# Conditioned transformer blocks with sparse, latent and forgetting attention, convolution, FFNs

A Trainium2 kernel in raw Bass, and a series of changes to it. Each change is traced through the code, then its result is given.

The kernel streams fp32 weight units through five raw SBUF buffers in the fixed sequence `order`. Most units are split into high and low float32r halves for three-pass TensorE matmuls, while the `ada` units yield modulation columns in `mod` straight from the raw buffer. `gbank` rotates over PSUM banks 0 to 2 and `mbank` over banks 3 to 6, bank 7 holds norm sums and attention outputs, and each `Bank` carries a `free` list of its last readers. `tmp()` rotates over four scratch slots with `tm_free`, and two square buffers `sqt` go with `sq_free`. `Eng.op` returns a semaphore token that other engines wait on, and deferred work sits in `later` until `flush()` or `tail` emits it.

## The inputs

The reference program's inputs, by name, type and shape:

~~~text
x: float32 [1, 256, 1024]
c: float32 [1, 1024]
w_ada: float32 [1, 1024, 6144]
b_ada: float32 [1, 6144]
attn_norm: float32 [1, 1024]
ffn_norm: float32 [1, 1024]
w_in: float32 [1, 1024, 5336]
nsa_q_norm: float32 [1, 128]
nsa_kc_norm: float32 [1, 128]
nsa_ks_norm: float32 [1, 128]
nsa_kw_norm: float32 [1, 128]
cmp_k_pe: float32 [1, 32, 128]
cmp_k_w1: float32 [1, 4096, 256]
cmp_k_w2: float32 [1, 256, 128]
cmp_v_pe: float32 [1, 32, 128]
cmp_v_w1: float32 [1, 4096, 256]
cmp_v_w2: float32 [1, 256, 128]
mla_cq_norm: float32 [1, 384]
mla_ckv_norm: float32 [1, 256]
w_uq: float32 [1, 384, 1536]
w_ukv: float32 [1, 256, 2048]
mla_q_norm: float32 [1, 192]
mla_k_norm: float32 [1, 192]
w_o: float32 [1, 1024, 1024]
w_up: float32 [1, 1024, 5632]
w_conv: float32 [1, 3, 5632]
b_conv: float32 [1, 5632]
w_down: float32 [1, 2816, 1024]
norm_mix_pre_2: float32 [2, 1024]
norm_mix_post_2: float32 [2, 1024]
norm_ffn_pre_2: float32 [2, 1024]
norm_ffn_post_2: float32 [2, 1024]
w_in_2: float32 [1, 1024, 3080]
b_forget_2: float32 [1, 8]
w_short_conv_2: float32 [1, 3, 512]
w_out_2: float32 [1, 1024, 1024]
w_pw1_2: float32 [1, 1024, 2048]
b_pw1_2: float32 [1, 2048]
w_dw_2: float32 [1, 31, 1024]
b_dw_2: float32 [1, 1024]
ln_g_2: float32 [1, 1024]
ln_b_2: float32 [1, 1024]
w_pw2_2: float32 [1, 1024, 1024]
b_pw2_2: float32 [1, 1024]
w_ffn_in_2: float32 [2, 1024, 5632]
w_ffn_out_2: float32 [2, 2816, 1024]
~~~

## The kernel

This version passes the check below. Parts that the changes do not touch are left out, as marked.

~~~python
from contextlib import ExitStack
import numpy as np
import concourse.bass as bass
from concourse import mybir
F32 = mybir.dt.float32
F32R = mybir.dt.float32r
ACT = mybir.ActivationFunctionType
ALU = mybir.AluOpType
AX = mybir.AxisListType.X
D, S = 1024, 256
NF = 22
NEG = -1e30
EPS = 1e-6
def _param_table():
    names = [("attn_norm", 8), ("ffn_norm", 8), ("b_ada", 48), ("c", 8), ("nsa_q_norm", 1), ("nsa_kc_norm", 1),
             ("nsa_ks_norm", 1), ("nsa_kw_norm", 1), ("q_sw", 1), ("ks_sw", 1), ("kw_sw", 1),
             ("cmp_k_pe", 32), ("cmp_v_pe", 32), ("mla_cq_norm", 3), ("mla_ckv_norm", 2),
             ("mq_nope", 1), ("mk_nope", 1), ("mq_rope", 1), ("mk_rope", 1), ("mq_rsw", 1), ("mk_rsw", 1),
             ("w_conv", 132), ("b_conv", 44), ("mix_pre", 16), ("mix_post", 16), ("ffn_pre", 16), ("ffn_post", 16),
             ("short", 12), ("b_pw1", 16), ("w_dw", 248), ("b_dw", 8), ("ln_g", 8), ("ln_b", 8), ("b_pw2", 8),
             ("b_forget", 8)]
    at, out = 0, {}
# ... lines 23 to 26 left out
PT_, NPAR = _param_table()
CT_ = {}
NCON = 0
# ... lines 30 to 34 left out
UNITS = {
# ... lines 36 to 44 left out
RAW = {"ada", "ck1", "ck2", "cv1", "cv2"}
class Eng:
    def __init__(self, e, sem):
        self.e, self.sem, self.n, self.seen = e, sem, 0, {}
    def wait(self, *toks):
        for t in toks:
            if t is None:
                continue
            if isinstance(t, list):
                self.wait(*t)
                continue
            sem, v = t
            if self.seen.get(sem.name, 0) < v:
                self.seen[sem.name] = v
                self.e.wait_ge(sem, v)
    def op(self, fn, *after):
        self.wait(*after)
        self.n += 1
        fn(self.e).then_inc(self.sem, 1)
        return (self.sem, self.n)
    def raw(self, fn, *after):
        self.wait(*after)
        fn(self.e)
    def dma(self, fn, sem, n, *after):
        self.wait(*after)
        fn(self.e).then_inc(sem, 16)
        return (sem, 16 * n)
class Bank:
    def __init__(self, t):
        self.t, self.free = t, []
def build(nc, ins, out):
    ctx = ExitStack()
    cnt = [0]
    def sb(shape, dt=F32, c=None, name=None):
        cnt[0] += 1
        return (c or ctx).enter_context(nc.sbuf_tensor(name or f"t{cnt[0]}", shape, dt))
    def sem(n):
        return ctx.enter_context(nc.semaphore(n))
    P, A, V, G, Y = (Eng(e, sem(n)) for e, n in ((nc.tensor, "s_pe"), (nc.scalar, "s_act"), (nc.vector, "s_dve"),
                                                 (nc.gpsimd, "s_pool"), (nc.sync, "s_sp")))
    def now():
        return [(E.sem, E.n) for E in (P, A, V, G)]
# ... lines 87 to 89 left out
    X = sb([128, 8, 256], name="X")
    t_par = Y.dma(lambda e: e.dma_start(par[:], ins["par"]), s_in[0], 1)
    def pc(name, i=0, n=1):
        a = PT_[name][0]
        return par[:, a + i:a + i + n]
    ones = sb([128, 128], name="ones")
    t_ones = V.op(lambda e: e.memset(ones[:], 1.0))
    def cc(name, a=0, b=None):
        o, k = CT_[name]
        return con[:, o + a:o + (k if b is None else b)]
    NR, NS = 5, 2
    rawt = [sb([128, 2048], name=f"raw{i}") for i in range(NR)]
    hit = [sb([128, 2048], F32R, name=f"whi{i}") for i in range(NS)]
    lot = [sb([128, 2048], F32R, name=f"wlo{i}") for i in range(NS)]
    s_w = [sem(f"s_w{i}") for i in range(NR)]
    order = []
    def seq(name, a=0, b=None):
        for i in range(a, len(UNITS[name]) if b is None else b):
            order.append((name, i))
    for i in range(4):
        seq("ada", 4 + i, 5 + i), seq("ada", i, i + 1)
        if i == 1:
            seq("win", 0, 1)
    seq("win", 1, 2)
    for i in range(6):
        seq("win", 2 + i, 3 + i)
    seq("ck1"), seq("ck2"), seq("cv1"), seq("cv2")
    seq("win", 10, 13), seq("win", 8, 10)
    seq("wg")
    seq("uq"), seq("ukv")
    for i in range(8):
        seq("win", 13 + i, 14 + i)
        seq("ada", 8 + i, 9 + i)
    for i in range(4):
        seq("wo", i, i + 1), seq("ada", 16 + i, 17 + i)
    seq("up")
    for i in range(4):
        seq("down", 3 * i, 3 * i + 2), seq("ada", 20 + i, 21 + i), seq("down", 3 * i + 2, 3 * i + 3)
    seq("win2"), seq("wf2"), seq("wout2"), seq("f0"), seq("g0")
    seq("pw1"), seq("pw2"), seq("f1"), seq("g1")
    off = {}
    for n, us in UNITS.items():
        o = 0
        for i, (nk, w) in enumerate(us):
            off[(n, i)] = (o, nk, w)
            o += 128 * nk * w
    raw_free = [[] for _ in range(NR)]
    split_free = [[] for _ in range(NS)]
    st = {"dma": 0, "split": 0, "nsplit": 0, "next": 0, "nrel": 0}
    slots = {}
    gone = set()
    def push_dma():
        i = st["dma"]
        if i >= len(order) or (i >= NR and i - NR not in gone):
            return
        st["dma"] += 1
# ... lines 146 to 150 left out
    def push_split():
# ... lines 152 to 166 left out
        for a, b in ((0, half * u["w"]), (half * u["w"], n)):
            h = A.op(lambda e: e.activation(hit[s][:, a:b], r[:, a:b], ACT.Copy), u["t"], *split_free[s])
            l = V.op(lambda e: e.tensor_tensor(lot[s][:, a:b], r[:, a:b], hit[s][:, a:b].bitcast(F32), ALU.subtract),
                     h, u["t"], *split_free[s])
# ... lines 171 to 175 left out
        push_dma()
    def take(name, ahead=2):
        i = st["next"]
        st["next"] += 1
        assert order[i][0] == name, (order[i], name)
        while st["split"] < st["dma"] and (
                st["split"] <= i or (st["nsplit"] - st["nrel"] < NS and st["split"] <= i + ahead)):
            push_split()
        u = slots[i]
        u["i"] = i
        return u
    def release(u, tok):
        if "s" in u:
            split_free[u["s"]] = [tok]
            st["nrel"] += 1
        else:
            raw_free[u["r"]] = [tok]
            gone.add(u["i"])
            push_dma()
            push_dma()
# ... lines 196 to 201 left out
    banks = [Bank(ctx.enter_context(nc.psum_tensor(f"ps{i}", [128, 512], F32))) for i in range(8)]
    gb, mb = banks[0:3], banks[3:8]
    rot = {"g": 0, "m": 0}
    def gbank():
        rot["g"] += 1
        return gb[rot["g"] % 3]
    def mbank():
        rot["m"] += 1
        return mb[rot["m"] % 4]
    PR = ((0, 0), (0, 1), (1, 0))
    class Act:
        def __init__(self, nch, c=None):
            self.h, self.l = sb([128, nch, 256], F32R, c), sb([128, nch, 256], F32R, c)
            self.tok = [None] * nch
            self.used = []
        def hl(self):
            return (self.h, self.l)
    def split_act(act, k, src, after, n=1):
        h = A.op(lambda e: e.activation(act.h[:, k:k + n, :], src, ACT.Copy), after, *act.used)
        l = V.op(lambda e: e.tensor_tensor(act.l[:, k:k + n, :], src, act.h[:, k:k + n, :].bitcast(F32), ALU.subtract),
# ... lines 222 to 224 left out
        return l
    def mm_fm(u, act, bank, col, first=True, k0=0, start=True, stop=True, last=True):
        P.wait(*bank.free) if first else None
        w, nk = u["w"], u["nk"]
        wt = (hit[u["s"]], lot[u["s"]])
        t = None
        fold = not (start and stop)
        for m in range(2):
            for kt in range(nk):
                P.wait(act.tok[k0 + kt], u["tok"][kt >= u["half"]])
                for j, (a, b) in enumerate(PR):
                    f = kt == 0 and j == 0 and (start and (m == 0 or not fold))
                    z = kt == nk - 1 and j == 2 and stop
                    lhs = wt[a][:, kt * w + col + m * 128:kt * w + col + m * 128 + 128]
                    rhs = act.hl()[b][:, k0 + kt, :]
                    dst = bank.t[:, m * 256:(m + 1) * 256]
                    fn = (lambda e, dst=dst, lhs=lhs, rhs=rhs, f=f, z=z:
                          e.matmul(dst, lhs, rhs, start=f, stop=z, skip_group_check=fold))
                    if m == 1 and kt == nk - 1 and j == 2:
                        t = P.op(fn)
                    else:
                        P.raw(fn)
        return t
    def mm_tm(u, act, bank, col, width):
        P.wait(*bank.free)
        w, nk = u["w"], u["nk"]
        wt = (hit[u["s"]], lot[u["s"]])
        for t in range(2):
            for kt in range(nk):
                P.wait(act.tok[kt], u["tok"][kt >= u["half"]])
                for j, (a, b) in enumerate(PR):
                    lhs = act.hl()[b][:, kt, t * 128:(t + 1) * 128]
# ... lines 257 to 265 left out
    H = Act(8)
# ... lines 267 to 273 left out
    tm_free = [[] for _ in range(4)]
    def tmp():
        cntr["tmp"] += 1
        i = cntr["tmp"] % 4
        return i, tm[i], tm_free[i]
    def v2(t):
        return t.rearrange("p (k t) -> p k t", t=256)
# ... lines 281 to 284 left out
        def __init__(self, n):
            self.bank, self.n, self.i, self.t = banks[7], n, 0, None
        def add(self, src, after, k=2, square=True):
            if square:
                cntr["sq"] += 1
                s = cntr["sq"] % 2
                sq = v2(sqt[s][:])[:, 0:k, :]
                t = A.op(lambda e: e.activation(sq, src, ACT.Square), after, *sq_free[s])
            else:
                sq, t = src, after
            P.wait(t)
            if self.i == 0:
                P.wait(*self.bank.free)
            for j in range(k):
                f, z = self.i == 0, self.i == self.n - 1
                self.i += 1
                fn = (lambda e, j=j, f=f, z=z: e.matmul(self.bank.t[:, 0:256], ones[:], sq[:, j, :], start=f, stop=z))
                if j == k - 1:
                    self.t = P.op(fn)
                else:
                    P.raw(fn, )
            if square:
                sq_free[s] = [self.t]
            return self.t
    def rstd_from(ps_ap, dim, after, n=256, eps=0):
        cntr["rst"] += 1
        s = cntr["rst"] % 2
        r = rst[s][:, 0:n]
        t1 = A.op(lambda e: e.activation(r, ps_ap, ACT.Ln, bias=epst[:, eps:eps + 1], scale=1.0 / dim),
                  after, t_eps, *rst_free[s])
        t2 = A.op(lambda e: e.activation(r, r, ACT.Exp, scale=-0.5), t1)
        return s, r, t1, t2
    def stat_of(src, src_toks):
        st_ = Stat(8)
        for k in range(0, 8, 2):
            st_.add(src[:, k:k + 2, :], [src_toks[k], src_toks[k + 1]])
        return st_
    def rms_parts(src, src_toks, gain, add, st_):
# ... lines 323 to 325 left out
        def lo(k, i, t, a, h):
            if add is None:
                fn = lambda e: e.tensor_tensor(H.l[:, k, :], t[:, 0:256], H.h[:, k, :].bitcast(F32), ALU.subtract)
            else:
# ... lines 330 to 332 left out
            H.tok[k] = [h, l]
            tm_free[i] = [l]
        def chunk(k):
            i, t, fr = tmp()
            a = V.op(lambda e: e.scalar_tensor_tensor(out=t[:, 0:256], in0=src[:, k, :], scalar=gain(k), in1=r,
                                                      op0=ALU.mult, op1=ALU.mult), t2, src_toks[k], g_tok[0], *fr)
            rst_free[s] = [a]
            if add is None:
                h = A.op(lambda e: e.activation(H.h[:, k, :], t[:, 0:256], ACT.Copy), a, *H.used)
            else:
                h = A.op(lambda e: e.activation(H.h[:, k, :], t[:, 0:256], ACT.Identity, bias=add(k)), a, *H.used)
            pend.append((k, i, t, a, h))
            if len(pend) > 2:
                lo(*pend.pop(0))
        def finish():
            while pend:
                lo(*pend.pop(0))
        return chunk, finish
    def rms_h(src, src_toks, gain, add=None, st_=None):
        chunk, finish = rms_parts(src, src_toks, gain, add, st_ or stat_of(src, src_toks))
        for k in range(8):
            chunk(k)
        finish()
    g_tok = [None]
    V.wait(t_par)
    A.wait(t_par)
    x_toks = [t_x] * 8
    cs = sb([128, 8], name="cs")
    mod = sb([128, 48], name="mod")
    gmod = sb([128, 16], name="gmod")
    ce = sb([128, 8], name="ce")
    a = A.op(lambda e: e.activation(ce[:], pc("c", 0, 8), ACT.Exp, scale=-1.0))
    a = V.op(lambda e: e.tensor_scalar(ce[:], ce[:], 1.0, None, ALU.add), a)
    a = V.op(lambda e: e.reciprocal(ce[:], ce[:]), a)
    t_cs = V.op(lambda e: e.tensor_tensor(cs[:], pc("c", 0, 8), ce[:], ALU.mult), a)
    mod_tok = [None] * 48
    later = []
    def flush():
        while later:
            later.pop(0)()
    def ada_on_pe(ui, x):
        u = take("ada", 0)
        r = rawt[u["r"]]
        b = gbank()
        P.wait(*b.free)
        P.wait(u["t"], t_cs)
        for kt in range(8):
            fn = lambda e: e.matmul(b.t[0:1, 0:256], cs[:, kt:kt + 1], r[:, kt * 256:kt * 256 + 256], start=kt == 0,
                                    stop=kt == 7)
            t = P.op(fn) if kt == 7 else P.raw(fn)
        release(u, t)
        c = A.op(lambda e: e.activation(x[0:1, 0:256], b.t[0:1, 0:256], ACT.Copy), t)
        b.free = [c]
        def turn():
            b = gbank()
            P.wait(*b.free)
            P.wait(c)
            P.raw(lambda e: e.matmul(b.t[:, 0:1], x[0:1, 0:128], ones[0:1, 0:1], start=True, stop=True))
            p = P.op(lambda e: e.matmul(b.t[:, 1:2], x[0:1, 128:256], ones[0:1, 0:1], start=True, stop=True))
            e_ = V.op(lambda e: e.tensor_tensor(mod[:, 2 * ui:2 * ui + 2], b.t[:, 0:2], pc("b_ada", 2 * ui, 2), ALU.add), p)
            b.free = [e_]
            mod_tok[2 * ui] = mod_tok[2 * ui + 1] = e_
        later.append(turn)
    def ada_unit(ui, ahead=2, own=None, fr0=None):
        u = take("ada", ahead)
        i, x, fr = tmp() if own is None else (None, own, fr0 or [])
        r = rawt[u["r"]]
        V.wait(u["t"], t_cs, *fr)
        t = [None, None]
        for kt in range(8):
            o = x[:, (kt % 2) * 256:(kt % 2) * 256 + 256]
            w = r[:, kt * 256:kt * 256 + 256]
            c1 = cs[:, kt:kt + 1]
            if kt < 2:
                t[kt] = V.op(lambda e: e.tensor_scalar(o, w, c1, None, ALU.mult))
            else:
                t[kt % 2] = V.op(lambda e: e.scalar_tensor_tensor(out=o, in0=w, scalar=c1, in1=o, op0=ALU.mult,
                                                                  op1=ALU.add), t[kt % 2])
        release(u, t[1])
        def sums():
            b = gbank()
            P.wait(*b.free)
            P.wait(t)
            for m in range(2):
                for j in range(2):
                    fn = lambda e: e.matmul(b.t[:, m:m + 1], x[:, j * 256 + m * 128:j * 256 + m * 128 + 128],
                                            ones[:, 0:1], start=j == 0, stop=j == 1)
                    if m == 1 and j == 1:
                        p = P.op(fn)
                    else:
                        P.raw(fn)
            if own is None:
                tm_free[i] = [p]
            elif fr0 is not None:
                fr0[:] = [p]
            e_ = V.op(lambda e: e.tensor_tensor(mod[:, 2 * ui:2 * ui + 2], b.t[:, 0:2], pc("b_ada", 2 * ui, 2), ALU.add), p)
            b.free = [e_]
            mod_tok[2 * ui] = mod_tok[2 * ui + 1] = e_
        later.append(sums)
    def win_part(u, b, k0, k1):
        if k0 == 0:
            P.wait(*b.free)
        wt = (hit[u["s"]], lot[u["s"]])
        for kt in range(k0, k1):
            P.wait(H.tok[kt], u["tok"][kt >= u["half"]])
            for m in range(2):
                for j, (a, c) in enumerate(PR):
# ... lines 440 to 445 left out
    def tail(j):
        later.pop(0)()
        later.pop(0)()
        g_tok[0] = V.op(lambda e: e.scalar_tensor_tensor(
            out=gmod[:, 2 * j:2 * j + 2], in0=mod[:, 8 + 2 * j:10 + 2 * j], scalar=1.0, in1=pc("attn_norm", 2 * j, 2),
            op0=ALU.add, op1=ALU.mult), mod_tok[9 + 2 * j])
        A.wait(mod_tok[2 * j])
        chunk(2 * j)
        chunk(2 * j + 1)
# ... lines 455 to 458 left out
    for j in range(4):
        ada_unit(4 + j, 0, sums[j][0])
        ada_on_pe(j, sums[j][1])
        if j == 0:
            A.wait(t_x)
            V.wait(t_x)
            chunk, finish = rms_parts(X, x_toks, lambda k: gmod[:, k:k + 1], lambda k: mod[:, k:k + 1],
                                      stat_of(X, x_toks))
        else:
            tail(j - 1)
        if j == 1:
            u0, b0 = take("win", 0), gbank()
    win_part(u0, b0, 0, 6)
    tail(3)
# ... lines 473 to 497 left out
    def make_tab(n, g, gs, c, s, *after):
        G.op(lambda e: e.tensor_scalar(tabs[n][0][:], cc(c), pc(g), None, ALU.mult), *after)
        tab_tok[n] = G.op(lambda e: e.tensor_scalar(tabs[n][1][:], cc(s), pc(gs), None, ALU.mult))
# ... lines 501 to 507 left out
    def bc2(t, n=2):
        return t.unsqueeze(1).to_broadcast([128, n, 256])
    def rope_pair(z, zs_ap, tab, dst, rr, toks):
        C, S_ = tabs[tab]
        n = z.shape[1]
        C, S_ = (C[:] if tab != "plain" else C), (S_[:] if tab != "plain" else S_)
# ... lines 514 to 527 left out
    def head_pair(bank, t, tab, dst, norm, done):
        i, zt, fr = tmp()
        zc = A.op(lambda e: e.activation(zt[:], bank.t[:], ACT.Copy), t, *fr)
        if norm:
            cntr["sq"] += 1
            s = cntr["sq"] % 2
            sq = sqt[s]
            tq = A.op(lambda e: e.activation(sq[:], bank.t[:], ACT.Square), t, *sq_free[s])
        bank.free = [zc] + ([tq] if norm else [])
        def second():
            rr = None
            pmb = mbank()
            ps = P.op(lambda e: e.matmul(pmb.t[:], cc("perm64"), zt[:], start=True, stop=True), zc, *pmb.free)
            if norm:
                smb = mbank()
                tp = P.op(lambda e: e.matmul(smb.t[:], ones[:], sq[:], start=True, stop=True), tq, *smb.free)
                sq_free[s] = [tp]
                ri, r, ta, tb = rstd_from(smb.t[:], 128, tp, 512)
                smb.free = [ta]
                rr = (v2(r), tb)
            t2, t4 = rope_pair(v2(zt[:]), v2(pmb.t[:]), tab, dst, rr, [ps, zc])
            pmb.free = [t2]
            tm_free[i] = [t4, ps]
            if norm:
                rst_free[ri] = [t4]
            done(t4)
        later.append(second)
    q_tok, k_tok, v_tok = [], {}, {}
    xc_tok = [None, None]
    t_xb = [None, None]
    def make_xb(kv, pe, tx):
        for g in range(2):
            for jj in range(2):
                src = xc[kv][:, g, 16 * jj:16 * jj + 240].rearrange("p (n r) -> p n r", r=16)
                dst = xb[kv][:, 16 * jj:16 * jj + 16, 15 * g:15 * g + 15].rearrange("p r n -> p n r")
                pb = pc(pe, 16 * jj, 16).unsqueeze(1).to_broadcast([128, 15, 16])
                t_xb[kv] = G.op(lambda e: e.tensor_tensor(dst, src, pb, ALU.add), tx)
    head_pair(b0, t0, "plain", xc[0][:], False, lambda t: make_xb(0, "cmp_k_pe", t))
    u = take("win")
    b = gbank()
    t = mm_fm(u, H, b, 0)
    release(u, t)
    for E in (V, A, P):
        E.wait(t_con)
    t_xcv = A.op(lambda e: e.activation(xc[1][:], v2(b.t[:]), ACT.Copy), t)
    b.free = [t_xcv]
    make_xb(1, "cmp_v_pe", t_xcv)
    flush()
    for i in range(6):
        u = take("win")
        b = gbank()
        t = mm_fm(u, H, b, 0)
        release(u, t)
        flush()
        if i < 4:
            head_pair(b, t, "q", q[:, 2 * i:2 * i + 2, :], True, lambda t: q_tok.extend([t, t]))
        else:
            n, dst = (("ks", ks), ("kw", kw))[i - 4]
            head_pair(b, t, n, dst[:], True, lambda t, n=n: k_tok.update({n: t}))
    flush()
    def sigmoid_mul(dst, z, e1, after):
        a = A.op(lambda e: e.activation(e1, z, ACT.Exp, scale=-1.0), after)
        a = V.op(lambda e: e.tensor_scalar(e1, e1, 1.0, None, ALU.add), a)
        a = V.op(lambda e: e.reciprocal(e1, e1), a)
        return V.op(lambda e: e.tensor_tensor(dst, z, e1, ALU.mult), a)
    t_kc = t_vc = None
    for kv, nm in enumerate(("ck", "cv")):
        b = gbank()
        P.wait(*b.free)
        P.wait(t_xb[kv])
        for ui in range(4):
            u = take(nm + "1")
            P.wait(u["t"])
            r = rawt[u["r"]]
            for j in range(8):
                jj = ui * 8 + j
                fn = lambda e: e.matmul(b.t[0:30, 0:256], xb[kv][:, jj, :], r[:, j * 256:j * 256 + 256],
                                        start=jj == 0, stop=jj == 31)
                if j == 7:
                    t = P.op(fn)
                else:
                    P.raw(fn)
            release(u, t)
            flush()
        zrow = hrow[kv]
        b2_ = mbank()
        tz = A.op(lambda e: e.activation(zrow[:], b.t[0:30, 0:256], ACT.Copy), t)
        b.free = [tz]
        P.wait(tz, *b2_.free)
        P.raw(lambda e: e.transpose(b2_.t[:, 0:30], zrow[:, 0:128], cc("ident")[0:30, 0:30]))
        t = P.op(lambda e: e.transpose(b2_.t[:, 32:62], zrow[:, 128:256], cc("ident")[0:30, 0:30]))
        z = b2_.t[:, 0:64].rearrange("p (m n) -> p m n", n=32)[:, :, 0:30]
        th = sigmoid_mul(hid[2 * kv][:], z, hid[2 * kv + 1][:], t)
        b2_.free = [th]
        u = take(nm + "2")
        r = rawt[u["r"]]
        b = gbank()
        P.wait(*b.free)
        P.wait(u["t"], th)
        if kv == 0:
            P.raw(lambda e, r=r, b=b: e.matmul(b.t[:, 0:30], r[:, 0:128], hid[0][:, 0, :], start=True, stop=False))
            t = P.op(lambda e, r=r, b=b: e.matmul(b.t[:, 0:30], r[:, 128:256], hid[0][:, 1, :], start=False, stop=True))
            release(u, t)
            cntr["sq"] += 1
            s = cntr["sq"] % 2
            tq = A.op(lambda e, b=b, s=s: e.activation(sqt[s][:, 0:30], b.t[:, 0:30], ACT.Square), t, *sq_free[s])
            smb = mbank()
            tp = P.op(lambda e, s=s, smb=smb: e.matmul(smb.t[:, 0:30], ones[:], sqt[s][:, 0:30], start=True, stop=True),
                      tq, *smb.free)
            sq_free[s] = [tp]
            ri, r_, ta, tb = rstd_from(smb.t[:, 0:30], 128, tp, 30)
            smb.free = [ta]
# ... lines 640 to 661 left out
    CK = sb([128, 6, 256], c=cp)
# ... lines 663 to 667 left out
    ckvn = Act(2, cp)
    cqn.used, ckvn.used = list(bar), list(bar)
    ck_tok = []
    for i in range(3):
        u = take("win")
        b = gbank()
        t = mm_fm(u, H, b, 0)
        release(u, t)
        tc = A.op(lambda e, b=b, i=i: e.activation(CK[:, 2 * i:2 * i + 2, :], v2(b.t[:]), ACT.Copy), t, *bar)
        b.free = [tc]
        ck_tok += [tc, tc]
        flush()
    def latent_norm(act, k0, n, gn, st_):
        ri, r, ta, tb = rstd_from(st_.bank.t[:, 0:256], 128 * n, st_.t)
        st_.bank.free = [ta]
        lat = []
        def lo(k, i, t, a, h):
            l = V.op(lambda e: e.tensor_tensor(act.l[:, k, :], t[:, 0:256], act.h[:, k, :].bitcast(F32), ALU.subtract),
                     h, a, *act.used)
            act.tok[k] = [h, l]
            tm_free[i] = [l]
        for k in range(n):
            i, t, fr = tmp()
            a = V.op(lambda e: e.scalar_tensor_tensor(out=t[:, 0:256], in0=CK[:, k0 + k, :], scalar=pc(gn, k), in1=r,
                                                      op0=ALU.mult, op1=ALU.mult), tb, *fr)
            h = A.op(lambda e: e.activation(act.h[:, k, :], t[:, 0:256], ACT.Copy), a, *act.used)
            lat.append((k, i, t, a, h))
            if len(lat) > 1:
                lo(*lat.pop(0))
        lo(*lat.pop(0))
        rst_free[ri] = [a]
    def latent_stat(k0, n):
        s_ = Stat(n)
        for k in range(n):
            s_.add(CK[:, k0 + k:k0 + k + 1, :], ck_tok[k0 + k], k=1)
        return s_
    for n, dst, act, k0, m, gn in (("vs", vs, cqn, 0, 3, "mla_cq_norm"), ("vw", vw, ckvn, 3, 2, "mla_ckv_norm")):
        u = take("win")
        b = gbank()
        t = mm_tm(u, H, b, 0, 256)
        release(u, t)
        v_tok[n] = A.op(lambda e: e.activation(dst[:], v2(b.t[:]), ACT.Copy), t)
        b.free = [v_tok[n]]
        latent_norm(act, k0, m, gn, latent_stat(k0, m))
        flush()
    u = take("wg")
    b = gbank()
    t = mm_tm(u, H, b, 0, 24)
    release(u, t)
# ... lines 717 to 719 left out
    t_gt = V.op(lambda e: e.reciprocal(gt[:], gtmp[:]), t1)
    flush()
    t_sqkr = A.op(lambda e: e.activation(sqkr[:], CK[:, 5, :], ACT.Square), ck_tok[5])
    pmb = mbank()
    ps = P.op(lambda e: e.matmul(pmb.t[:, 0:256], cc("perm32"), CK[:, 5, :], start=True, stop=True), ck_tok[5], *pmb.free)
    t2, t_krb = rope_pair(CK[:, 5:6, :], pmb.t[:, 0:256].unsqueeze(1), "mk", krb[:].unsqueeze(1), None, [ps])
    pmb.free = [t2]
    CR = mqr
    mq_tok, mqr_tok = [None] * 8, [None] * 8
    mk_tok, mkr_tok = [None] * 8, [None] * 8
    def mla_pair(nope, nope_tok_, rsq, ones2, t_r, gain, rope_part):
        cntr["sq"] += 1
        s = cntr["sq"] % 2
        tq = A.op(lambda e: e.activation(v2(sqt[s][:]), nope, ACT.Square), nope_tok_, *sq_free[s])
        smb = mbank()
        P.wait(*smb.free)
# ... lines 736 to 750 left out
    def staged(fn):
        pipe.append(fn)
        if len(pipe) > 1:
            pipe.pop(0)()
# ... lines 755 to 779 left out
        def rope_part(r, tb):
            V.op(lambda e: e.tensor_tensor(mqr[0:64, p_, :], mqr[0:64, p_, :], r[0:64, 0, :], ALU.mult), t4, tb)
            return V.op(lambda e: e.tensor_tensor(mqr[64:128, p_, :], mqr[64:128, p_, :], r[64:128, 1, :], ALU.mult))
# ... lines 783 to 785 left out
        def second():
            tn, tr = sec()
            for h in (2 * p_, 2 * p_ + 1):
                mq_tok[h], mqr_tok[h] = tn, tr
        return second
    def mk_pair(p_):
        def rope_part(r, tb):
            V.op(lambda e: e.tensor_tensor(mkr[0:64, 2 * p_, :], krb[0:64, :], r[0:64, 0, :], ALU.mult), t_krb, tb, t_mkr0)
            return V.op(lambda e: e.tensor_tensor(mkr[64:128, 2 * p_ + 1, :], krb[64:128, :], r[64:128, 1, :], ALU.mult))
        sec = mla_pair(mk[:, 2 * p_:2 * p_ + 2, :], knope_tok[p_], sqkr[:], ("ones_lo", "ones_lo"), t_sqkr,
                       "mk_nope", rope_part)
        def second():
            tn, tr = sec()
            for h in (2 * p_, 2 * p_ + 1):
                mk_tok[h], mkr_tok[h] = tn, tr
# ... lines 801 to 826 left out
    def soft_tiles(c, after):
        Pb[:] = [sb([128, 384], c=c) for _ in range(3)]
        PTb[:] = [sb([128, 384], c=c) for _ in range(2)]
        sm[:] = [sb([128, 8], c=c) for _ in range(3)]
        pb_free[:] = [list(after) for _ in range(3)]
        pt_free[:] = [list(after) for _ in range(2)]
    soft_tiles(cp2, after_cp)
    SB, TB, OB = [banks[3], banks[4]], [banks[5], banks[6]], banks[7]
    class Job:
        def __init__(self, lhs, rhs, deps, vals, vdep, scale, gate=None, mask=None, start=True, stop=True, cmp=0,
                     done=None):
            self.lhs, self.rhs, self.deps, self.vals, self.vdep = lhs, rhs, deps, vals, vdep
            self.scale, self.gate, self.mask, self.masktok = scale, gate, mask, None
            self.start, self.stop, self.cmp, self.done = start, stop, cmp, done
# ... lines 841 to 907 left out
    def stage_pv(j):
# ... lines 909 to 916 left out
        else:
            pt = PTb[j.n % 2]
            v0, v1 = j.vals
            P.raw(lambda e: e.matmul(OB.t[:, 0:256], v0, pt[:, 0:256], start=j.start, stop=True, skip_group_check=True))
            t = P.op(lambda e: e.matmul(OB.t[:, 128:256], v1, pt[:, 256:384], start=False, stop=j.stop,
                                        skip_group_check=True))
            pt_free[j.n % 2] = [t]
        if j.done:
            j.done(t)
    def run_jobs(jobs, fill, prep=None):
        for m, j in enumerate(jobs):
            j.m = m
        n = len(jobs)
        for i in range(-2, n + 1):
            if i + 2 < n:
                stage_scores(jobs[i + 2])
            if 0 <= i + 1 < n:
                stage_norm(jobs[i + 1])
            if 0 <= i < n:
                stage_turn(jobs[i])
            if i + 2 < n:
                stage_softmax(jobs[i + 2])
            if prep:
                prep(i + 4)
            if 0 <= i - 1:
                stage_pv(jobs[i - 1])
            if fill and i >= -1:
                f = fill.pop(0)
                if f:
                    f()
        while fill:
            f = fill.pop(0)
            if f:
                f()
# ... lines 951 to 956 left out
    gate_tok = [None] * 16
    def gate_unit(i):
        def f():
            u = take("win")
            b = gbank()
            t = mm_fm(u, H, b, 0)
            release(u, t)
            c = A.op(lambda e: e.activation(gates[:, 2 * i:2 * i + 2, :], v2(b.t[:]), ACT.Tanh, scale=0.5), t, *after_cp)
            b.free = [c]
            gate_tok[2 * i] = gate_tok[2 * i + 1] = c
            H.used = [t]
            flush()
            ada_unit(8 + i, 2, sqt[i % 2], sq_free[i % 2])
        return f
    cgate = [gate_unit(0), gate_unit(1)]
    b = SB[0]
    P.wait(*b.free)
    P.wait(t_kc, *q_tok)
    for t_ in range(2):
        for h in range(8):
            o = (t_ * 8 + h) * 15
            fn = lambda e, o=o, t_=t_, h=h: e.matmul(b.t[:, o:o + 15], q[:, h, t_ * 128:(t_ + 1) * 128],
                                                     kcn[:, (h // 4) * 15:(h // 4) * 15 + 15], start=True, stop=True)
            if t_ == 1 and h == 7:
                t = P.op(fn)
# ... lines 982 to 985 left out
    SC = 128.0 ** -0.5
    c4 = cs_[:].rearrange("p (t h) n -> p t h n", t=2)
    def cm(name):
        return cc(name).rearrange("p (t n) -> p t n", t=2).unsqueeze(2).to_broadcast([128, 2, 8, 15])
    def per(x):
        return x.unsqueeze(2).to_broadcast([128, 16, 15])
# ... lines 992 to 1008 left out
        def f(t):
            d = V.op(lambda e: e.scalar_tensor_tensor(out=gates[:, h, :], in0=gates[:, h, :], scalar=1.0,
                                                      in1=OB.t[:, 0:256], op0=ALU.add, op1=ALU.mult), t, gate_tok[h])
            OB.free = [d]
            ga_tok[h] = d
        return f
    comb_tok = [None] * 8
    def mla_done(h):
        def f(t):
            i, x, fr = tmp()
            d = V.op(lambda e: e.scalar_tensor_tensor(out=x[:, 0:256], in0=gates[:, 8 + h, :], scalar=1.0,
                                                      in1=OB.t[:, 0:256], op0=ALU.add, op1=ALU.mult), t,
                     gate_tok[8 + h], *fr)
            OB.free = [d]
            d = V.op(lambda e: e.tensor_tensor(x[:, 0:256], x[:, 0:256], gates[:, h, :], ALU.add), d, ga_tok[h])
            l = split_act(H, h, x[:, 0:256].unsqueeze(1), d)
            tm_free[i] = [l]
        return f
    fill = []
# ... lines 1028 to 1031 left out
    for h in range(8):
        g = h // 4
        for br, (kk, vv, kt_, vt_) in enumerate(((ks, vs, k_tok["ks"], v_tok["vs"]), (kw, vw, k_tok["kw"], v_tok["vw"]))):
            jobs.append(Job([q[:, h, :]], [kk[:, g, :]], [q_tok[h], kt_],
                            (vv[:, 0, g * 128:(g + 1) * 128], vv[:, 1, g * 128:(g + 1) * 128]), vt_, SC,
                            gate=gt4[:, :, h, 1 + br], start=br == 0, stop=False))
        jobs.append(Job(None, None, None, None, t_vc, SC, cmp=h + 1, start=False, stop=True, done=nsa_done(h)))
    for h in range(8):
        jobs.append(Job([mq[:, h, :], mqr[:, h // 2, :]], [mk[:, h, :], mkr[:, h, :]],
                        [mq_tok[h], mqr_tok[2 * (h // 2)], mqr_tok[2 * (h // 2) + 1], mk_tok[h], mkr_tok[h]],
                        (mv[:, 0, h * 128:(h + 1) * 128], mv[:, 1, h * 128:(h + 1) * 128]), mv_tok, 192.0 ** -0.5,
                        done=mla_done(h)))
    run_jobs(jobs, fill)
    def resid(name, act, gate, ada0, nk3=False):
        toks = [None] * 8
        st_ = Stat(8)
        for c_ in range(4):
            b = gbank()
            for g3 in range(3 if nk3 else 1):
                u = take(name)
                t = mm_fm(u, act, b, 0, first=g3 == 0, k0=8 * g3, start=g3 == 0, stop=(g3 == 2 or not nk3))
                release(u, t)
                if g3 == 1 or not nk3:
                    flush()
                    ada_unit(ada0 + c_)
            if nk3:
                flush()
            if c_:
                st_.add(X[:, 2 * c_ - 2:2 * c_, :], toks[2 * c_ - 1])
            for m in range(2):
                k = 2 * c_ + m
                toks[k] = V.op(lambda e, b=b, m=m, k=k: e.scalar_tensor_tensor(
                    out=X[:, k, :], in0=b.t[:, m * 256:(m + 1) * 256], scalar=gate(k), in1=X[:, k, :],
                    op0=ALU.mult, op1=ALU.add), t, mod_tok[40 + k] if nk3 else None)
            b.free = [toks[2 * c_ + 1]]
        st_.add(X[:, 6:8, :], toks[7])
        flush()
        act.used = [t]
        return toks, st_
    flush()
    V.wait(*mod_tok[0:32])
    t_hg = V.op(lambda e: e.tensor_scalar(mod[:, 16:24], mod[:, 16:24], 0.5, None, ALU.mult))
    V.wait(t_hg)
    x_toks, x_st = resid("wo", H, lambda k: mod[:, 16 + k:17 + k], 16)
    bar = now()
    cp2.close()
    ph.close()
    uw, uw_free, gls = [], [], []
    def ffn_tiles(after):
        c = ExitStack()
        gls[:] = [Act(NF, c)]
        gls[0].used = list(after)
        uw[:] = [sb([128, 2, 256], c=c) for _ in range(3)]
        uw_free[:] = [list(after) for _ in range(3)]
        return c
    def ffn_up(name, conv):
        pend = []
        def late_hi(q):
            q["h"] = A.op(lambda e: e.activation(gls[0].h[:, q["c"], :], q["x"][:, 0:256], ACT.Copy), q["m"], *gls[0].used)
        def late_lo(q):
            l = V.op(lambda e: e.tensor_tensor(gls[0].l[:, q["c"], :], q["x"][:, 0:256],
                                               gls[0].h[:, q["c"], :].bitcast(F32), ALU.subtract), q["h"], q["m"],
                     *gls[0].used)
            gls[0].tok[q["c"]] = [q["h"], l]
            tm_free[q["i"]] = [l]
        def silu_mul(q):
            w = q["w"]
            a2 = A.op(lambda e: e.activation(w[:, 1, :], w[:, 1, :], ACT.Silu), q["a"])
            q["m"] = V.op(lambda e: e.tensor_tensor(q["x"][:, 0:256], w[:, 0, :], w[:, 1, :], ALU.mult), a2, q["a"],
                          *q["fr"])
            uw_free[q["wi"]] = [q["m"]]
        for c_ in range(NF):
            u = take(name)
            b = gbank()
            t = mm_fm(u, H, b, 0)
            release(u, t)
            z = v2(b.t[:])
            wi = c_ % 3
            w = uw[wi]
            i, x, fr = tmp()
            q = dict(c=c_, i=i, x=x, fr=fr, wi=wi, w=w)
            p = pend.pop(0) if pend else None
            if conv:
                if p:
                    silu_mul(p)
                a = [None, None]
                for m in range(2):
                    a[m] = A.op(lambda e: e.activation(w[:, m, :], z[:, m, :], ACT.Identity, bias=pc("b_conv", 2 * c_ + m),
                                                       scale=pc("w_conv", (2 * c_ + m) * 3 + 2)), t, *uw_free[wi])
                t_id = a[1]
# ... lines 1122 to 1130 left out
                if p:
                    late_lo(p)
            else:
                if p:
                    late_hi(p)
                a2 = A.op(lambda e: e.activation(w[:, 0, :], z[:, 0, :], ACT.Silu), t, *uw_free[wi])
                if p:
                    late_lo(p)
                q["m"] = V.op(lambda e: e.tensor_tensor(x[:, 0:256], w[:, 0, :], z[:, 1, :], ALU.mult), a2, *fr)
                uw_free[wi] = [q["m"]]
                b.free = [q["m"]]
            pend.append(q)
        p = pend.pop(0)
        if conv:
            silu_mul(p)
        late_hi(p)
        late_lo(p)
        H.used = [t]
    A.wait(*mod_tok[0:40])
    V.wait(*mod_tok[0:40])
    g_tok[0] = V.op(lambda e: e.scalar_tensor_tensor(out=gmod[:, 8:16], in0=mod[:, 32:40], scalar=1.0,
                                                     in1=pc("ffn_norm", 0, 8), op0=ALU.add, op1=ALU.mult))
    rms_h(X, x_toks, lambda k: gmod[:, 8 + k:9 + k], lambda k: mod[:, 24 + k:25 + k], st_=x_st)
    fc = ffn_tiles(bar)
    ffn_up("up", True)
    x_toks, x_st = resid("down", gls[0], lambda k: mod[:, 40 + k:41 + k], 20, nk3=True)
    fc.close()
    bar = now()
    Mt = sb([128, 8, 256])
    m_free = [bar]
    def project_m(name, act, nk3=False, bias=None):
        st_ = Stat(8)
        pend = []
        for c_ in range(4):
            b = gbank()
            for g3 in range(3 if nk3 else 1):
                u = take(name)
                t = mm_fm(u, act, b, 0, first=g3 == 0, k0=8 * g3, start=g3 == 0, stop=(g3 == 2 or not nk3))
                release(u, t)
            if bias is None:
                tc = A.op(lambda e, b=b, c_=c_: e.activation(Mt[:, 2 * c_:2 * c_ + 2, :], v2(b.t[:]), ACT.Copy), t, *m_free[0])
            else:
                for m in range(2):
                    tc = A.op(lambda e, b=b, c_=c_, m=m: e.activation(
                        Mt[:, 2 * c_ + m, :], b.t[:, m * 256:(m + 1) * 256], ACT.Identity, bias=bias(2 * c_ + m)), t,
                        *m_free[0])
            b.free = [tc]
# ... lines 1178 to 1182 left out
        st_.add(Mt[:, 2 * k:2 * k + 2, :], tk)
        act.used = [t]
        return st_
    def post(st_, gain, stat=True):
# ... lines 1187 to 1205 left out
    def add(k, a):
        V.op(lambda e: e.tensor_tensor(X[:, k, :], X[:, k, :], Mt[:, k, :], ALU.add), a)
    ph = ExitStack()
    rms_h(X, x_toks, lambda k: pc("mix_pre", k), st_=x_st)
    bar = now()
    gbt, gct = sb([128, 4, 256], c=ph), sb([128, 4, 256], c=ph)
# ... lines 1212 to 1327 left out
    def prep(h):
        if 0 <= h < 8:
            mh_free[h % 3] = [jobs[h - 3].tm] if h >= 3 else []
            _, jobs[h].masktok = fox_mask(h)
# ... lines 1332 to 1347 left out
    U = sb([128, 8, 286], c=ph)
    Cv = sb([128, 8, 256], c=ph)
    mu = sb([128, 256], c=ph)
    NPE = 10
# ... lines 1352 to 1369 left out
    def conv_end(c_, b):
        cv = Cv[:, c_, :]
        cv_tok[c_] = V.op(lambda e: e.tensor_tensor(cv, cv, b.t[:, 0:256], ALU.add), chain[c_], ct_tok[c_])
        b.free = [cv_tok[c_]]
# ... lines 1374 to 1428 left out
    def ln_lo(k, i, x, a, h):
        l = V.op(lambda e: e.tensor_tensor(H.l[:, k, :], x[:, 0:256], H.h[:, k, :].bitcast(F32), ALU.subtract), h, a)
        H.tok[k] = [h, l]
        tm_free[i] = [l]
# ... lines 1433 to 1462 left out
def _cols(v):
    return np.asarray(v).reshape(-1, 128).T
def _units(w, ks, cols):
    parts = []
    kt = w.reshape(-1, 128, w.shape[1])
    for c in cols:
        for k in ks:
            parts.append(kt[k[0]:k[1]][:, :, c].transpose(1, 0, 2).reshape(-1))
    return np.concatenate(parts)
# ... lines 1472 to 1474 left out
    def put(n, a):
        o, k = CT_[n]
        c[:, o:o + k] = a
# ... lines 1478 to 1505 left out
_OFFS = np.cumsum([0, 1024, 256, 256, 256, 256, 256, 256, 24, 384, 256, 64, 2048])
# ... lines 1507 to 1510 left out
    def put(n, a):
        o, k = PT_[n]
        par[:, o:o + k] = a
# ... lines 1514 to 1544 left out
    def blocks(a, n, w=256):
        return [np.arange(a + w * j, a + w * (j + 1)) for j in r(n)]
# ... lines 1547 to 1564 left out
    def pairs(n, f):
        return [np.concatenate([np.arange(128 * c, 128 * c + 128), np.arange(f + 128 * c, f + 128 * c + 128)]) for c in r(n)]
# ... lines 1567 to 1578 left out
def kernel(**inputs):
# ... lines 1580 to 1583 left out
    ins = {n: nc.dram_tensor(n, a.shape, F32, kind="ExternalInput").ap() for n, a in arrays.items()}
    out = nc.dram_tensor("out", (128, 2048), F32, kind="ExternalOutput").ap()
# ... lines 1586 to 1590 left out
~~~

## The check

Each version is built for the chip and then run in the instruction-level simulator with its race detector on. The run must end, and the outputs must be finite and agree with the reference within bounds. A version can fail by a data race (a PSUM bank conflict among them), a semaphore race, a deadlock, NaN or inf, wrong values, a read of memory that it has not written, or a refusal by the build. The simulator fills memory that was never written with NaN and refuses most reads of bytes that still belong to an earlier tile.

## Change 1, to the kernel above

~~~diff
--- before.py
+++ after.py
@@ -423,8 +423,6 @@
                         P.raw(fn)
             if own is None:
                 tm_free[i] = [p]
-            elif fr0 is not None:
-                fr0[:] = [p]
             e_ = V.op(lambda e: e.tensor_tensor(mod[:, 2 * ui:2 * ui + 2], b.t[:, 0:2], pc("b_ada", 2 * ui, 2), ALU.add), p)
             b.free = [e_]
             mod_tok[2 * ui] = mod_tok[2 * ui + 1] = e_
~~~

The change drops the branch in `ada_unit`'s `sums` that stored the last matmul's token `p` into the caller's list, so `sq_free[i % 2]` no longer records those reads of `sqt`. Two things are to be checked: whether `ada_unit`'s next VectorE writes into the same `sqt` buffer still follow those matmuls, and whether the first `ACT.Square` of `Stat.add` after the gate units follows them too.

In `gate_unit` the call `flush()` stands ahead of `ada_unit(8 + i, 2, sqt[i % 2], sq_free[i % 2])`, so the `sums` of gate unit i is emitted by gate unit i + 1. It ends in `e_`, a `V.op` that waits on `p`. The next writes into `sqt[i % 2]` come from gate unit i + 2 and stand behind `e_` on V. The Trainium skill, "PSUM — Partial Sum Buffer", gives VectorE a strict FIFO and has matmuls complete in program order, so `p` covers the three raw matmuls before it. Those writes follow all four reads without any entry in `sq_free`.

Gate units 6 and 7 are the last gate units to use the two buffers, and the `flush()` after `run_jobs(jobs, fill)` emits any `sums` still in `later`. In `resid` the first `st_.add` comes at `c_` = 1, where `ACT.Square` waits on `toks[1]`. That is a V count issued after both `e_` operations, each of which waited on its own `p`. Both buffers have been read before either is squared into.

Verdict: it passes the check.

Result: the version passed the check.

## Change 2, to the kernel above

~~~diff
--- before.py
+++ after.py
@@ -384,7 +384,7 @@
         c = A.op(lambda e: e.activation(x[0:1, 0:256], b.t[0:1, 0:256], ACT.Copy), t)
         b.free = [c]
         def turn():
-            b = gbank()
+            b = mbank()
             P.wait(*b.free)
             P.wait(c)
             P.raw(lambda e: e.matmul(b.t[:, 0:1], x[0:1, 0:128], ones[0:1, 0:1], start=True, stop=True))
~~~

The change makes `turn`, the deferred half of `ada_on_pe`, take its PSUM bank from `mbank` instead of `gbank`. Two things are to be checked: whether the shifted `gbank` rotation keeps the bank held as `b0` away from other users while `win_part`'s accumulation is open, and whether the bank `mbank` returns carries a `free` list covering every earlier access, with `turn`'s own read recorded for its next user.

`gbank` cycles over three banks, and `b0` is taken at `j == 1`. With `turn` out of that cycle, the later calls are the row of `ada_on_pe` at j = 2 (+1), `sums` in `tail(1)` (+2), the row at j = 3 (+3), `sums` in `tail(2)` (+4) and `sums` in `tail(3)` (+5). Only +3 returns to `b0`. That row is written and copied inside the loop, leaving `b.free = [c]`, and `win_part(u0, b0, 0, 6)` runs after the loop with `P.wait(*b.free)`. Once its accumulation is open, the +5 call lands two banks further on, so its `start` clears none of the partial sums.

`mbank` indexes `mb[rot["m"] % 4]`, banks 3 to 6, while `Stat` uses `banks[7]`. The four `turn` calls draw four different banks. No printed line touches those banks earlier, and `Bank` starts with `free` empty. Each `turn` writes two columns, `e_` waits on `p` and reads them, and `b.free = [e_]` records that read. Later users such as `head_pair`'s `*pmb.free` wait on it.

Verdict: it passes the check.

Result: the version passed the check.

## Change 3, to the kernel above

This one passes the check and is taken as given; a later change starts from it.

~~~diff
--- before.py
+++ after.py
@@ -370,8 +370,9 @@
     def flush():
         while later:
             later.pop(0)()
-    def ada_on_pe(ui, x):
-        u = take("ada", 0)
+    def ada_on_pe(ui, own=None, fr0=None):
+        u = take("ada", 0 if fr0 is None else 2)
+        i, x, fr = tmp() if own is None else (None, own, fr0 or [])
         r = rawt[u["r"]]
         b = gbank()
         P.wait(*b.free)
~~~

## Change 4, on top of change 3

~~~diff
--- before.py
+++ after.py
@@ -382,7 +382,7 @@
                                     stop=kt == 7)
             t = P.op(fn) if kt == 7 else P.raw(fn)
         release(u, t)
-        c = A.op(lambda e: e.activation(x[0:1, 0:256], b.t[0:1, 0:256], ACT.Copy), t)
+        c = A.op(lambda e: e.activation(x[0:1, 0:256], b.t[0:1, 0:256], ACT.Copy), t, *fr)
         b.free = [c]
         def turn():
             b = gbank()
@@ -967,7 +967,7 @@
             gate_tok[2 * i] = gate_tok[2 * i + 1] = c
             H.used = [t]
             flush()
-            ada_unit(8 + i, 2, sqt[i % 2], sq_free[i % 2])
+            ada_on_pe(8 + i, sqt[i % 2], sq_free[i % 2])
         return f
     cgate = [gate_unit(0), gate_unit(1)]
     b = SB[0]
~~~

The change moves the gate units' modulation work from `ada_unit` to `ada_on_pe` with `sqt[i % 2]` and `sq_free[i % 2]`, and makes its ScalarE copy wait on `fr`. Two things are to be checked: whether the next copy into an `sqt` buffer follows the `turn` matmuls that read it, given what `sq_free` records, and whether the later `ACT.Square` of `Stat.add` follows the last of them.

`turn` goes into `later`, and gate unit i + 1 calls `flush()` before its own `ada_on_pe`. PE therefore receives the two `turn` matmuls of gate unit i ahead of the eight row matmuls of gate unit i + 2. The copy of unit i + 2 into `sqt[i % 2]` waits on `t`, the last of those eight. `sq_free[i % 2]` never receives this `p`; `*fr` lists only readers from before the gate units. The Trainium skill, "TensorE: Matmul & The Clock Gate", states that matmuls start and complete in program order, so `s_pe` cannot reach `t` before both `turn` matmuls have finished reading.

After `run_jobs(jobs, fill)` a `flush()` emits the `turn` still waiting. Each `turn` ends in `e_`, a `V.op` that waits on `p`. In `resid`, `ACT.Square` of the first `st_.add` waits on `toks[1]`, a VectorE count issued behind the `e_` of gate units 6 and 7. VectorE's queue is strict FIFO, so that count implies both last reads, one in each `sqt` buffer, are complete.

Verdict: it passes the check.

Result: the version passed the check.

## Change 5, on top of change 1

~~~diff
--- before.py
+++ after.py
@@ -370,8 +370,9 @@
     def flush():
         while later:
             later.pop(0)()
-    def ada_on_pe(ui, x):
-        u = take("ada", 0)
+    def ada_on_pe(ui, own=None):
+        u = take("ada", 2 if own is None else 0)
+        i, x, fr = tmp() if own is None else (None, own, [])
         r = rawt[u["r"]]
         b = gbank()
         P.wait(*b.free)
@@ -381,7 +382,7 @@
                                     stop=kt == 7)
             t = P.op(fn) if kt == 7 else P.raw(fn)
         release(u, t)
-        c = A.op(lambda e: e.activation(x[0:1, 0:256], b.t[0:1, 0:256], ACT.Copy), t)
+        c = A.op(lambda e: e.activation(x[0:1, 0:256], b.t[0:1, 0:256], ACT.Copy), t, *fr)
         b.free = [c]
         def turn():
             b = gbank()
@@ -389,13 +390,15 @@
             P.wait(c)
             P.raw(lambda e: e.matmul(b.t[:, 0:1], x[0:1, 0:128], ones[0:1, 0:1], start=True, stop=True))
             p = P.op(lambda e: e.matmul(b.t[:, 1:2], x[0:1, 128:256], ones[0:1, 0:1], start=True, stop=True))
+            if own is None:
+                tm_free[i] = [p]
             e_ = V.op(lambda e: e.tensor_tensor(mod[:, 2 * ui:2 * ui + 2], b.t[:, 0:2], pc("b_ada", 2 * ui, 2), ALU.add), p)
             b.free = [e_]
             mod_tok[2 * ui] = mod_tok[2 * ui + 1] = e_
         later.append(turn)
-    def ada_unit(ui, ahead=2, own=None, fr0=None):
+    def ada_unit(ui, ahead=2, own=None):
         u = take("ada", ahead)
-        i, x, fr = tmp() if own is None else (None, own, fr0 or [])
+        i, x, fr = tmp() if own is None else (None, own, [])
         r = rawt[u["r"]]
         V.wait(u["t"], t_cs, *fr)
         t = [None, None]
@@ -964,7 +967,7 @@
             gate_tok[2 * i] = gate_tok[2 * i + 1] = c
             H.used = [t]
             flush()
-            ada_unit(8 + i, 2, sqt[i % 2], sq_free[i % 2])
+            ada_on_pe(8 + i)
         return f
     cgate = [gate_unit(0), gate_unit(1)]
     b = SB[0]
~~~

The change runs the gate units' modulation through `ada_on_pe` with a rotating `tmp()` buffer in place of `sqt`, releasing the slot in `turn`, and drops `fr0` from `ada_unit`. Two things are to be checked: whether the last gate unit's `tm` slot stays unclaimed by `mla_done` until its deferred `turn` has read it, and whether `tm_free[i]` names that slot's latest reader whenever `tmp()` returns it.

Gate unit 7 claims a slot by `tmp()` in `ada_on_pe(8 + i)`, its copy `c` fills row 0, and `turn` goes into `later`. Units 0 to 6 have theirs emitted by the next gate unit's `flush()`; for unit 7 the next printed one follows `run_jobs(jobs, fill)`. Every gate unit multiplies `H`, and `mla_done(h)` overwrites chunk h with `split_act(H, h, ...)`, so all gate units precede `mla_done(0)`. Eight `mla_done` calls then claim among four slots, and h = 3 and h = 7 receive unit 7's slot.

For unit 7's slot `tm_free[i] = [p]` executes only inside `turn`, so neither claim's `*fr` names that reader. At h = 7 the VectorE `scalar_tensor_tensor` into `x[:, 0:256]` waits on `t`, that job's last matmul. The `turn` matmuls stand behind `t` on PE and wait only on `b.free` and `c`. Nothing orders this write against their reads of row 0, which is a data race. The write at h = 3 has already destroyed the row, but wrong values show only in the final comparison, which the race precedes.

Verdict: it fails with a data race.

Result: the version failed with a data race.

~~~text
RaceCondition: Single-core race (core 0)
WRITE(tm0) without proper synchronization with prior op READ(tm0) which is PE instruction #1757, but this WRITE is only synchronized with PE instructions through #1756.
Prior Instruction I-3587 :  PE Matmult out=[dt.float32@ps2_set:[[512, 128], [1, 1]]] in=[dt.float32@ones_set:[[128, 1], [1, 1]], dt.float32@tm0_set:[[512, 1], [1, 128]]] start_tensor_calc=True stop_tensor_calc=True tile_size=(32, 128) tile_position=(0, 0) 
[cut]
~~~
